# A change to a kernel

A Trainium2 kernel in Tile. Each change is traced through the code before it is run; then its result is given, and at the end why.

## The inputs

From the reference program:

~~~python
D_MODEL = 1024
BATCH = 1
SEQ = 256
DEPTH = 2
CHUNK = 64
N_A_LAYERS = DEPTH // 2
N_B_LAYERS = DEPTH - N_A_LAYERS
GMLP_BLOCK = 128
GMLP_WIDTH = D_MODEL
GMLP_GROUPS = 8
GMLP_GROUP_DIM = GMLP_WIDTH // GMLP_GROUPS
N_HEADS = 16
HEAD_DIM = D_MODEL // N_HEADS
LEFT_CHUNKS = 8
BAND = (LEFT_CHUNKS + 1) * CHUNK
PAD = LEFT_CHUNKS * CHUNK
REL_CLIP = 128
REL_SIZE = 2 * REL_CLIP + 1
D_FF = ((8 * D_MODEL // 3 + 127) // 128) * 128
CONV_WIDTH = 3
EPS = 1e-6
NEG_INF = -1e30
PLE_DIM = 256
SB_HEADS = 8
SB_HEAD_DIM = 64
SB_WIDTH = SB_HEADS * SB_HEAD_DIM
RW_HEADS = 8
RW_HEAD_DIM = 64
RW_WIDTH = RW_HEADS * RW_HEAD_DIM
RW_DECAY_LORA = 64
RW_AAA_LORA = 64
RW_GATE_LORA = 160
RW_GN_EPS = 64e-5
RW_IN = 3 * RW_WIDTH + RW_DECAY_LORA + RW_AAA_LORA + RW_GATE_LORA
HYB_IN = 3 * SB_WIDTH + RW_IN
HYB_OUT = SB_WIDTH + RW_WIDTH
MLA_HEADS = 16
MLA_NOPE = 64
MLA_ROPE = 32
MLA_V = 64
MLA_Q_RANK = 384
MLA_KV_RANK = 256
MLA_DOWN = MLA_Q_RANK + MLA_KV_RANK + MLA_ROPE
def setup_inputs(seed=0):
    out = dict(first_inputs(seed))
    for name, value in second_inputs(seed + 1).items():
        if name != "x":
            out[name + "_2"] = value
    return out
def setup_inputs(seed=0):
    import zlib
    import numpy as np
    out = dict(_drawn_inputs(seed))
    spreads = {}
    factors = {'a_v_norm_g': 5.007,
     'a_b_s': 7.592,
     'kv_norm_g': 8.0,
     'b_norm_g': 8.0,
     'f_conv_b': 5.26,
     'ffn_conv_b_2': 8.0,
     'ple_gate_norm_2': 5.866,
     'rw_a0_2': 4.227,
     'rw_k_k_2': 2.999,
     'rw_ln_w_2': 3.168,
     'rw_ln_b_2': 8.0,
     'mla_q_norm_2': 8.0,
     'mla_kv_norm_2': 5.198}
    for name, (base, spread) in spreads.items():
        noise = np.random.default_rng([zlib.crc32(name.encode()), seed]).standard_normal(out[name].shape)
        drawn = base * np.exp(spread * noise) if base else spread * noise
        out[name] = __import__('jax').numpy.asarray(drawn.astype(out[name].dtype))
    for name, factor in factors.items():
        out[name] = (out[name] * factor).astype(out[name].dtype)
    return out
~~~

## The kernel

This version passes the check below. Parts that the changes do not touch are left out, as marked.

~~~python
import math
from collections import deque
from contextlib import ExitStack, contextmanager
import numpy as np
import concourse.bass as bass
import concourse.tile as tile
from concourse import mybir
F32 = mybir.dt.float32
F32R = mybir.dt.float32r
I32 = mybir.dt.int32
AF = mybir.ActivationFunctionType
ALU = mybir.AluOpType
AX = mybir.AxisListType
E = mybir.EngineType
NOSYNC = mybir.DependencyInfo(mybir.DependencyClass.NoSync, mybir.DependencyReason.DATA)
PSUM = bass.MemoryType.PSUM
P = 128
S = 256
D = 1024
KD = D // P
FF = 2816
KF = FF // P
CT = 8
HT = 2
LOOK = 2
NEG = -1e30
# ... lines 27 to 49 left out
def _shape_consts():
# ... lines 51 to 55 left out
    diag = np.where(i[None, :] <= i[:, None], 0.0, NEG).astype(f)
# ... lines 57 to 75 left out
    km = np.zeros((P, P), f)
# ... lines 77 to 80 left out
    cols = np.zeros((P, 8), f)
    cols[:, 0] = inv[i % 16]
    for e, (c0, s0) in enumerate(((64, 96), (32, 0))):
        ph, a, one = np.zeros(P), np.zeros(P), np.ones(P)
        ph[c0:c0 + 32] = math.pi / 2
        a[c0:c0 + 32] = 1.0
        a[s0:s0 + 32] = sgn
        one[c0:c0 + 32] = 0.0
        one[s0:s0 + 32] = 0.0
        cols[:, 1 + 3 * e], cols[:, 2 + 3 * e], cols[:, 3 + 3 * e] = ph, a, one
    c["rope"] = cols
    return c
CONSTS = _shape_consts()
CGROUP = {
    "c0": ["ident", "ones", "hones"],
# ... lines 96 to 101 stand in the diff
class Sums:
    def __init__(self, net, tag="sqa"):
        self.net, self.tag, self.acc = net, tag, None
    def add(self, h, scale=1.0):
        net = self.net
        sq = net.t(net.sp, [P, S], self.tag if self.acc is None else "sq")
        net.nc.scalar.activation(sq, h, AF.Square, scale=scale)
        if self.acc is not None:
            a2 = net.t(net.sp, [P, S], self.tag)
            net.nc.vector.tensor_tensor(a2, self.acc, sq, ALU.add)
            sq = a2
        self.acc = sq
    def total(self, ps):
        for t in range(2):
            self.net.mm(ps[:, t:t + 1], self.acc[:, t * P:t * P + P], self.net.cst["ones"][:, 0:1])
    def mean(self, dim):
        net = self.net
        ps = net.pa([P, 2])
        self.total(ps)
        x = net.t(net.sp, [P, 2], "msq")
# ... lines 122 to 134 stand in the diff
        self.dg = self.net.diag(self.rT)
    def spread(self):
        self.rb = self.net.bcast(dg=self.dg)
    def pair(self):
        return self.rb.unsqueeze(1).to_broadcast([P, 2, S])
class Last:
    def __init__(self, net, p):
        self.net, self.p, self.sq, self.n = net, p, [], 0
        self.hg = net.t(p, [P, KD, S], "hg", bufs=1)
        self.ps = net.po([P, 2])
# ... lines 145 to 170 stand in the diff
            net.mm(ps, net.cst["ones"], dg[:, t])
            for k in range(2):
                o = net.t(self.p, [P, KD // 2, P], "out", bufs=4)
                ks = slice(k * KD // 2, (k + 1) * KD // 2)
                v.tensor_tensor(o, self.hg[:, ks, t * P:t * P + P], ps.unsqueeze(1).to_broadcast([P, KD // 2, P]), ALU.mult)
                (net.nc.sync, net.nc.scalar)[k].dma_start(out=out[:, ks, t], in_=o)
class Hidden:
    def __init__(self, net, p):
        self.net, self.p, self.H, self.pr = net, p, [], None
# ... lines 180 to 191 left out
    def last(self, x, y):
        self.product(x, y)
        self.high()
        self.low()
class Embed:
    def __init__(self, net, l, p):
        self.net, self.l, self.p = net, l, p
        pt = net.t(p, [P, 2, S], "ple_p", bufs=1)
        net.nc.sync.dma_start(out=pt, in_=net.d["p"][l])
        self.X = [net.split_plain(pt[:, k]) for k in range(2)]
        self.E, self.sums = [], Sums(net, "sqb")
    def step(self, i):
        net = self.net
# ... lines 205 to 223 left out
class Net:
# ... lines 225 to 233 left out
        self.raw = pool("raw", 4)
        self.whp = pool("whp", 3)
        self.wlp = pool("wlp", 3)
        self.sp = pool("sp", 2)
        self.xp = pool("xp", KD)
        self.side = 0
        self.psg = pool("psg", 3, space=PSUM)
# ... lines 241 to 246 left out
        self.cst = {}
# ... lines 248 to 251 left out
    def t(self, pool, shape, tag, dt=F32, **k):
        return pool.tile(shape, dt, tag=tag, name=self.uid(tag), **k)
    def pg(self, shape=(P, 512)):
        return self.t(self.psg, list(shape), "g")
    def ps(self, shape):
        return self.t(self.pss, list(shape), "s")
    def pt(self, shape):
        return self.t(self.pst, list(shape), "t")
    def po(self, shape):
        return self.t(self.pso, list(shape), "o")
    def pa(self, shape=(P, 512)):
        self.turn ^= 1
        return (self.ps if self.turn else self.pt)(shape)
    def mm(self, out, lhsT, rhs, start=True, stop=True):
        self.nc.tensor.matmul(out, lhsT=lhsT, rhs=rhs, start=start, stop=stop, skip_group_check=True)
# ... lines 267 to 275 left out
    def col(self, name, idx=(0,), j=0):
        o = VOFF[name, idx] + j
        return self.vec[:, o:o + 1]
    def cols(self, name, idx=(0,), n=KD):
        o = VOFF[name, idx]
        return self.vec[:, o:o + n]
    def _chunk(self, c):
# ... lines 283 to 285 left out
        raw = self.t(self.raw, [P, CT * P], "raw")
# ... lines 287 to 289 left out
        parts = [slice(o, o + n) for o in range(0, CT * P, n)]
# ... lines 291 to 296 left out
    def after(self, ins):
        if self.fence is not None:
            self.tc.add_manual_dep(ins.ins, self.fence.ins.name, NOSYNC, reason="order")
    def w(self, name, idx, k0, cols, n=1):
        i = len(self.spec)
        c, o = divmod(i, CT)
        assert o + n <= CT
        for k in range(c, c + 1 + LOOK):
            self._chunk(k)
        for k in range(n):
            self.spec.append((name, idx, k0, cols(k) if callable(cols) else cols))
        hi, lo = self.chunks[c]
        return hi[:, o * P:(o + n) * P], lo[:, o * P:(o + n) * P]
    def gemm_tile(self, X, ps, name, idx, cols, first=True, k0=0, ks=None, n=None):
        n = n or len(X)
        for k in range(*(ks or (0, n))):
            xh, xl = X[k]
            wh, wl = self.w(name, idx, k0 + k * P, cols)
            self.mm(ps, wh, xh, start=first and k == 0, stop=False)
            self.mm(ps, wh, xl, start=False, stop=False)
            self.mm(ps, wl, xh, start=False, stop=k == n - 1)
    def gemm_pair(self, X, ps, name, idx, parts, late=False, mid=None):
        n = len(X)
        for ks in ((0, n - 1), (n - 1, n)) if late else ((0, n),):
            for j, cols in enumerate(parts):
                if mid and j:
                    mid()
# ... lines 324 to 334 stand in the diff
                self.mm(ps2[t], xl[:, ts], wh, start=False, stop=False)
                self.mm(ps2[t], xh[:, ts], wl, start=False, stop=k == n - 1)
    @contextmanager
    def phase(self, name, xbufs=1):
        self.side ^= 1
        with self.tc.tile_pool(name=name, bufs=2, side="right" if self.side else "left", reuse_waits="tile") as p:
            self.p, self.xbufs = p, xbufs
            yield p
    def xtile(self, own=True):
        if own:
            return [self.t(self.p, [P, S], n, F32R, bufs=self.xbufs) for n in ("xh", "xl")]
        return [self.t(self.xp, [P, S], n, F32R) for n in ("xh", "xl")]
    def split(self, h, gain, own=True):
        xh, xl = self.xtile(own)
        self.nc.scalar.activation(xh, h, AF.Copy, scale=gain)
        self.nc.vector.scalar_tensor_tensor(xl, h, gain, xh.bitcast(F32), ALU.mult, ALU.subtract)
        return xh, xl
    def enter(self, gains):
        n = Norm(self, gains)
        n.scale()
        n.spread()
        return n.X, n.rT, n.rb
    def split_plain(self, src, xh=None, xl=None):
        if xh is None:
            xh, xl = self.xtile()
# ... lines 360 to 362 left out
    def newton(self, x, n, out=None, alone=False):
        v, sp = self.nc.vector, self.sp
# ... lines 365 to 374 left out
        for k in range(3):
            v.scalar_tensor_tensor(a, y, -0.5, y, ALU.mult, ALU.mult)
            v.tensor_tensor(b, a, x, ALU.mult)
            last = v.scalar_tensor_tensor(ys[k], b, 1.5, y, ALU.add, ALU.mult)
# ... lines 379 to 382 left out
    def stats(self, tiles, dim):
        sums = Sums(self)
        for h in tiles:
            sums.add(h)
        rT = self.newton(sums.mean(dim), 2)
        return rT, self.bcast(rT)
    def diag(self, rT):
        dg = self.t(self.sp, [P, 2, P], "dg")
        for t in range(2):
            self.nc.vector.tensor_scalar(dg[:, t], self.cst["ident"], rT[:, t:t + 1], None, ALU.mult)
        return dg
    def bcast(self, rT=None, dg=None):
        dg = self.diag(rT) if dg is None else dg
        ps = self.pa([P, S])
        self.mm(ps, self.cst["ones"], dg.rearrange("p a b -> p (a b)"))
        rb = self.t(self.sp, [P, S], "rb", bufs=3)
        self.nc.scalar.copy(rb, ps)
        return rb
    def add_h(self, i, ps):
        self.nc.vector.tensor_tensor(self.h[i], ps, self.h[i], ALU.add)
    def proj_residual(self, X, name, idx, tiles=range(KD), late=False):
        if late:
            ps = self.pg([P, 2, S])
            self.gemm_pair(X, ps, name, idx, [((i * P, P),) for i in tiles[0:2]], late=True)
            for j in range(2):
                self.add_h(tiles[j], ps[:, j])
            tiles = tiles[2:]
        for i in tiles:
            ps = self.pg([P, S])
            self.gemm_tile(X, ps, name, idx, ((i * P, P),))
            self.add_h(i, ps)
# ... lines 414 to 426 left out
    def gmlp(self):
        nc, d = self.nc, self.d
        v, a = nc.vector, nc.scalar
        nm = Norm(self, self.cols("a_norm_g"), 2)
        X = nm.X
        with self.phase("gmlp", 8) as p, self.pe_order():
# ... lines 433 to 458 left out
            x2 = self.t(p, [P, 2], "vms2")
# ... lines 460 to 489 left out
            def gate(*groups):
                for g in groups:
                    s2 = self.t(p, [P, S], "gs2")
                    v.tensor_tensor(s2, M[g], U[g], ALU.mult)
                    G.append(self.split_plain(s2))
# ... lines 495 to 500 left out
            up(6, 1)
            gate(4, 5)
            mix(6)
# ... lines 504 to 574 stand in the diff
                r = slice(64 * e, 64 * e + 64)
                if b == 0:
                    self.mm(po[r], vh[e][0], wts[e][:, 0:256], stop=False)
# ... lines 578 to 584 stand in the diff
            tile = {}
            plan = {(0, 1): [lambda: self.tc.keep_in_program_order(self.nc.scalar.preload_act_table(func))], (0, 13): [nm.scale], (1, 11): [nm.spread]}
            def put(i, n, f, j):
                plan.setdefault((i, n), []).append(lambda: f(j, tile[j]))
# ... lines 589 to 591 left out
            for i in range(3, KF):
                for n, f in zip((0, 1, 9), stages):
                    put(i, n, f, i - 1)
            for i in range(KF):
                tile[i] = self.pg([P, 2, S])
                cols = [(((j * KF + i) * P, P),) for j in range(2)]
                for n, (j, k) in enumerate(steps if i else sorted(steps, key=lambda x: x[1] == KD - 1)):
                    for f in plan.get((i, n), ()):
                        f()
                    self.gemm_tile(nm.X, tile[i][:, j], name, (l,), cols[j], first=j == 0, ks=(k, k + 1))
                extra(i)
            ps = self.pg([P, S])
            for k in range(KF):
                if k < 3:
                    stages[k](KF - 1, tile[KF - 1])
# ... lines 607 to 612 stand in the diff
    def ffn1(self, l):
        nc = self.nc
        v, a = nc.vector, nc.scalar
        nm = Norm(self, self.cols("f_norm_g", (l,)))
        with self.phase(f"ffn1_{l}") as p:
            pads = [self.t(p, [P, 2, S + 2], f"pad{i}", bufs=1) for i in range(3)]
            for t in pads:
                nc.gpsimd.memset(t[:, :, 0:2], 0.0)
            hid = Hidden(self, p)
            C = {}
            def scaled(i, ps):
                v.tensor_tensor(pads[i % 3][:, :, 2:], ps, nm.pair(), ALU.mult)
                if i > 1:
                    hid.product(*C.pop(i - 1))
            def conv(i, ps):
                if i == 1:
                    hid.product(*C.pop(0))
                cc, pad = [], pads[i % 3]
                cw = lambda k, j: self.col("f_conv_w", (l, k), j * KF + i)
                for j in (1, 0):
                    c0 = self.t(p, [P, S], "c0", bufs=3)
# ... lines 634 to 649 left out
    def between(self, step):
        v, sp, B = self.nc.vector, self.sp, self.btw
# ... lines 652 to 654 left out
            self.tc.keep_in_program_order(v.tensor_tensor(g, gf, self.cols("attn_norm_2", (0,)), ALU.mult))
# ... lines 656 to 661 left out
        if step == 1:
            ps = self.pa([P, 4])
            for k in range(2):
                B["sums"][k].total(ps[:, 2 * k:2 * k + 2])
            x = self.t(sp, [P, 4], "msq4", bufs=1)
            y = self.t(sp, [P, 2], "msq")
            v.tensor_scalar(x[:, 0:2], ps[:, 0:2], 1.0 / D, EPS, ALU.mult, ALU.add)
            v.tensor_scalar(y, x[:, 0:2], EPS, None, ALU.mult)
            v.scalar_tensor_tensor(x[:, 2:4], ps[:, 2:4], 1.0 / D, y, ALU.mult, ALU.add)
            B["r"] = self.newton(x, 4, alone=True)
            B["rT"] = B["r"][:, 2:4]
            B["dg"] = self.diag(B["rT"])
        if step == 2:
            B["rb"] = self.bcast(dg=B["dg"])
        if step == 3:
# ... lines 677 to 683 stand in the diff
        with self.phase(f"ffn2_{l}", 2) as p:
            pads = [self.t(p, [P, 2, S + 2], f"pad{i}", bufs=1) for i in range(3)]
            for t in pads:
                nc.gpsimd.memset(t[:, 1, 0:2], 0.0)
            hid = Hidden(self, p)
            C = {}
            def scaled(i, ps):
                v.tensor_tensor(pads[i % 3][:, :, 2:], ps, nm.pair(), ALU.mult)
                if i > 1:
                    hid.product(C.pop(i - 1), pads[(i - 1) % 3][:, 0, 2:])
            def conv(i, ps):
                if i == 1:
                    hid.product(C.pop(0), pads[0][:, 0, 2:])
                pad = pads[i % 3]
                cw = lambda k: self.col("ffn_conv_w_2", (l, k), i)
                c0 = self.t(p, [P, S], "c0", bufs=3)
                a.activation(c0, pad[:, 1, 2:], AF.Identity, bias=self.col("ffn_conv_b_2", (l,), i), scale=cw(2))
                hid.high()
                c1 = self.t(p, [P, S], "c1", bufs=3)
                v.scalar_tensor_tensor(c1, pad[:, 1, 1:S + 1], cw(1), c0, ALU.mult, ALU.add)
                C[i] = self.t(p, [P, S], "c2", bufs=3)
                v.scalar_tensor_tensor(C[i], pad[:, 1, 0:S], cw(0), c1, ALU.mult, ALU.add)
            def act(i, ps):
                hid.low()
                ge = self.t(p, [P, S], "sg")
                a.activation(ge, C[i], AF.Gelu)
# ... lines 710 to 716 stand in the diff
                if last:
                    last.write()
# ... lines 719 to 725 stand in the diff
            return ps
        def gate(i, n, ps):
            z = self.t(p, [P, 2, S], "ple_z")[:, 0:n]
            v.tensor_tensor(z, ps, nm.pair()[:, 0:n], ALU.mult)
            th = self.t(p, [P, 2, S], "ple_t")[:, 0:n]
            a.activation(th, z, AF.Tanh, scale=0.5)
            ge = self.t(p, [P, 2, S], "ple_g")[:, 0:n]
            v.scalar_tensor_tensor(ge, th, 1.0, E[i // 2][:, i % 2:i % 2 + n], ALU.add, ALU.mult)
# ... lines 734 to 739 stand in the diff
        second = product(2, 2)
        nm.spread()
        gate(0, 2, first)
        gate(2, 2, second)
# ... lines 744 to 750 stand in the diff
        v, a, g = nc.vector, nc.scalar, nc.gpsimd
        self.between(0)
        with self.phase("hyb") as p:
            self.hybrid_body(p, self.btw["X"])
    def hybrid_body(self, p, X):
        nc, d, cst = self.nc, self.d, self.cst
        v, a, g = nc.vector, nc.scalar, nc.gpsimd
        self.load_consts(p, "c1")
        NTM, NST, NB2 = 10, 5, 18
        f1 = lambda dt=F32: self.t(p, [P, S], "f1", dt, bufs=20)
        tm = lambda *sh: self.t(p, list(sh) or [P, S], "tm", bufs=NTM)
        b2 = lambda *sh: self.t(p, [P, *sh], "b2", bufs=NB2)
        st = lambda: self.t(p, [P, 384], "st", bufs=NST)
# ... lines 764 to 777 left out
        pads = [one(f"rpad{i}", P, 2, S + 1) for i in range(2)]
# ... lines 779 to 784 left out
        E = one("E", P, 4, 4, 65)
# ... lines 786 to 795 left out
        R = dict(kx={}, rx={}, vx={}, gl={}, qa={}, kv={}, kr={}, vr={}, ENL={}, TA={}, KP={}, KR={}, BK={}, GR={}, GB={},
                 MA={}, Y={}, Y2={}, Z={}, W={}, G1={}, BG={}, bo={}, BV={}, BT={}, ST={}, YC={}, OB={}, out={}, ps={}, ps2={})
        cnt = [0]
        def mixed(step, *parts):
            n, key = len(parts), parts[0][0]
# ... lines 801 to 803 left out
                self.gemm_tile(X, R["ps"][key][:, step], "hyb_w_in_2", (0,), parts[step][1], first=step == 0)
# ... lines 805 to 807 left out
            v.tensor_tensor(pad[:, 0:n, 1:], R["ps"][key], self.btw["rb"].unsqueeze(1).to_broadcast([P, n, S]), ALU.mult)
# ... lines 809 to 958 left out
            v.tensor_tensor(R["W"][q], ps, bc8(f"lev{l}"), ALU.mult)
# ... lines 960 to 968 left out
        def val(j):
            ps = self.pa([P, 4, 2, 64])
            x = R["vx"][j]
            for c in range(4):
                cs = slice(c * 64, c * 64 + 64)
                self.mm(ps[64:128, c, 0], x[0:64, cs], cst["ident"][0:64, 0:64])
                self.mm(ps[0:64, c, 1], x[64:128, cs], cst["ident"][64:128, 64:128])
            a.copy(SV[64:128, j, :, 0], ps[64:128, :, 0])
            a.copy(SV[0:64, j, :, 1], ps[0:64, :, 1])
            ps = self.pa([P, S])
            self.mm(ps, cst["bones"], R["KP"][j])
            R["bo"][j] = f1()
            v.tensor_tensor(R["bo"][j], ps, x, ALU.mult)
# ... lines 982 to 1092 left out
            v.scalar_tensor_tensor(q, ps, 0.125, self.btw["rb"], ALU.mult, ALU.mult)
# ... lines 1094 to 1118 left out
        def sz(j, e):
# ... lines 1120 to 1122 left out
            th = st()
            a.activation(th, ps, AF.Tanh, scale=0.5)
            sg = th
            v.scalar_tensor_tensor(sg, th, 1.0, cst["sbmask"], ALU.add, ALU.mult)
            b = st()
# ... lines 1128 to 1130 left out
            v.tensor_tensor_scan(ex[:, 130:386], b[:, 128:384], b[:, 128:384], 1.0, ALU.mult, ALU.bypass)
            w = sg
            v.tensor_tensor(w[:, 0:128], sg[:, 0:128], ex[:, 0:128], ALU.mult)
            v.tensor_tensor(w[:, 128:384], sg[:, 128:384], ex[:, 129:385], ALU.mult)
# ... lines 1135 to 1143 stand in the diff
            X = dict(enumerate(OA)) if ks[1] == 4 else OA + [R["OB"][k] for k in range(4)]
            self.gemm_tile(X, R["out"][q][:, j], "hyb_w_out_2", (0,), (((2 * q + j) * P, P),), first=j == 0, ks=ks, n=KD)
        def pp(q, j):
            out(q, j, (0, 4))
# ... lines 1148 to 1158 stand in the diff
        for t in range(n):
            self.nc.tensor.transpose(ps[:, t * P:t * P + P], r[:, t * 8:t * 8 + 8], self.cst["ident"])
        o = self.t(p, [8, 2 * P], "rows", bufs=1)[:, 0:n * P]
        self.nc.scalar.copy(o, ps)
        return o
# ... lines 1164 to 1284 stand in the diff
            self.gmlp()
        if "f0" in stages:
            self.ffn1(0)
        if "att" in stages:
            self.attention_block1()
        if "f1" in stages:
# ... lines 1291 to 1300 stand in the diff
            for i in range(KD):
                self.nc.sync.dma_start(out=self.d["out"][:, i * S:i * S + S], in_=self.h[i])
def pack_weights(inputs, spec, nchunks):
    wall = np.zeros((nchunks, P, CT, P), np.float32)
    for i, (name, idx, k0, pieces) in enumerate(spec):
# ... lines 1306 to 1308 left out
        for j in idx:
            w = w[j]
        c, o = divmod(i, CT)
        at = 0
        for c0, n in pieces:
# ... lines 1314 to 1317 left out
def pack_inputs(inputs):
# ... lines 1319 to 1322 left out
    for name, idx, n in VECS:
# ... lines 1324 to 1336 left out
    dg = inputs["b_rel_bias"][0][:, np.clip(q - k, -128, 128) + 128]
    of = inputs["b_rel_bias"][0][:, np.clip(q + P - k, -128, 128) + 128]
# ... lines 1339 to 1347 left out
def build(nc, inputs, stages=None, nchunks=NCH):
# ... lines 1349 to 1370 left out
~~~

## The check

Each version is built for the chip and then run in the instruction-level simulator with its race detector on. The run must end, and the outputs must be finite and agree with the reference within bounds. A version can fail by a data race, a semaphore race, a deadlock, NaN or inf, wrong values, a read of memory that it has not written, or a refusal by the build. The simulator fills memory that was never written with NaN and refuses most reads of bytes that still belong to an earlier tile. Tile gives a tile its slot at its first write; tiles of one tag take their slots in the order in which the code first writes them, while other ready work may be reordered; a deadlock over slots is found when the kernel is built.

## Change 1, to the kernel above

~~~diff
--- before.py
+++ after.py
@@ -96,6 +96,21 @@
     "c1": ["sbmask", "anti", "bones", "sel", "reset", "gmask", "amask", "eye64", "lev4", "lev5"],
     "c2": ["causal", "kmap", "rope"],
 }
+ATT_ORDER = """
+val.0.0 val.0.1 val.0.2 val.0.3 val.0.4 val.0.5 val.0.6 val.0.7 val.1.0 ns val.1.1 val.1.2 val.1.3 val.1.4 val.1.5
+val.1.6 nb val.1.7 vev.0 vev.1 xq k.0 q.0 s.0.0 s.0.1 t.0.0 t.0.1 pv.0 k.1 q.1 s.1.0 s.1.1 t.1.0 t.1.1 pv.1 k.2 q.2
+s.2.0 s.2.1 t.2.0 t.2.1 pv.2 k.3 q.3 s.3.0 s.3.1 t.3.0 t.3.1 pv.3 k.4 q.4 s.4.0 s.4.1 t.4.0 t.4.1 pv.4 k.5 q.5 s.5.0
+s.5.1 t.5.0 t.5.1 pv.5 k.6 q.6 s.6.0 s.6.1 t.6.0 t.6.1 pv.6 k.7 q.7 s.7.0 s.7.1 t.7.0 t.7.1 pv.7 oa.0 ob.0 oa.1 ob.1
+oa.2 ob.2 oa.3 ob.3 oa.4 ob.4 oa.5 ob.5 oa.6 ob.6 oa.7 ob.7
+"""
+MLA_ORDER = """
+dn.0.0.0.7 dn.0.1.0.7 dn.0.0.7.8 dn.0.1.7.8 ns dn.1.0 dn.1.1.0.5 nb ev.0 xkv dn.1.1.5.8 ev.1 dn.2.0 nkv dn.2.1 val.0.0
+val.0.1 ev.2 xq vev.0 bkv val.1.0 val.1.1 nq vev.1 kr bq k.0 q.0.0 q.0.1 s.0.0 s.0.1 t.0.0 t.0.1 pv.0 k.1 q.1.0 q.1.1
+s.1.0 s.1.1 t.1.0 t.1.1 pv.1 k.2 q.2.0 q.2.1 s.2.0 s.2.1 t.2.0 t.2.1 pv.2 k.3 q.3.0 q.3.1 s.3.0 s.3.1 t.3.0 t.3.1 pv.3
+k.4 q.4.0 q.4.1 s.4.0 s.4.1 t.4.0 t.4.1 pv.4 k.5 q.5.0 q.5.1 s.5.0 s.5.1 t.5.0 t.5.1 pv.5 k.6 q.6.0 q.6.1 s.6.0 s.6.1
+t.6.0 t.6.1 pv.6 k.7 q.7.0 q.7.1 s.7.0 s.7.1 t.7.0 t.7.1 pv.7 oa.0 ob.0 oa.1 ob.1 oa.2 ob.2 oa.3 ob.3 oa.4 ob.4 oa.5
+ob.5 oa.6 ob.6 oa.7 ob.7
+"""
 HYB_ORDER = """
 kx.0.0 btw.1 kx.0.1 btw.2 kx.0.2 kx.1.0 kx.1.1 kx.1.2 wal.0 wal.1 wal.2 rx.0.0 rx.0.1 rx.0.2 kn.0 kn.1 kn.2 kn.3 rx.1.0 rx.1.1 rx.1.2 lora_.0 lora_.1 knf vx.0.0 vx.0.1 vx.0.2 lora_.2 lora_.3 prep.0 prep.1 vx.1.0 vx.1.1 vx.1.2 prep.2 gp.0 gl.0 gl.2 prep.3 gp.1 qa.0 am.0 gp.2 qa.1 gp.3 am.1 invl qa.2 val.0 val.1 bv.0 qa.3 val.2 val.3 bv.1 kv.0.0 kv.0.1 kv.0.2 invc kv.0.3 kv.0.4 kv.0.5 kv.0.6 kv.0.7 bt.0.0 bt.1.0 bt.0.1 bt.1.1 invs jk.0 kv.1.0 jk.1 kv.1.1 jk.2 jk.3 kv.1.2 lw_.4.0 sz.0.0 lw_.4.1 kv.1.3 ly.0 sz.0.1 ly.1 kv.1.4 lz.0 sz.1.0 lz.1 kv.1.5 lw_.5.0 sz.1.1 lw_.5.1 kv.1.6 lz.0 kv.1.7 lz.1 btw.3 gt.0 ck.0 jv.0 ct.0 jv.1 gt.1 cs_.0 gt.2 cy.0 ck.1 sp.0 ct.1 sz.2.0 cs_.1 sz.2.1 cy.1 ck.2 sp.1 ct.2 sz.3.0 cs_.2 gn.0 sz.3.1 cy.2 ck.3 gv.0 sp.2 ct.3 gvf.0 gt.3 sp.3 cy.3 ob.0.0 pp.0.0 gn.1 pp.0.1 gv.1 ob.1.0 pp.1.0 pp.1.1 pp.2.0 gvf.1 pp.2.1 ob.0.1 ob.1.1 pf.0.0 pf.0.1 pf.1.0 pf.1.1 pf.2.0 pf.2.1 pf.3.0.0 pf.3.1.0
 """
@@ -122,13 +137,13 @@
         net.nc.vector.tensor_scalar(x, ps, 1.0 / dim, EPS, ALU.mult, ALU.add)
         return x
 class Norm:
-    def __init__(self, net, gains, n=KD):
-        self.net, self.gains, self.sums, self.X = net, gains, Sums(net), []
+    def __init__(self, net, gains, n=KD, own=False):
+        self.net, self.gains, self.own, self.sums, self.X = net, gains, own, Sums(net), []
         self.take(0, n)
     def take(self, i0, i1):
         for i in range(i0, i1):
             h = self.net.h[i]
-            self.X.append(self.net.split(h, self.gains[:, i:i + 1], False))
+            self.X.append(self.net.split(h, self.gains[:, i:i + 1], self.own))
             self.sums.add(h)
     def scale(self):
         self.rT = self.net.newton(self.sums.mean(D), 2)
@@ -145,26 +160,31 @@
     def add(self, i, n):
         net = self.net
         h = net.hh[i // HT][:, i % HT:i % HT + n]
-        sq = net.t(self.p, [P, 2, S], "hsq")[:, 0:n]
+        sq = net.t(self.p, [P, 2, S], "hsq", bufs=4)[:, 0:n]
         net.nc.scalar.activation(sq, h, AF.Square)
         self.sq += [sq[:, j] for j in range(n)]
         for j in range(n):
             net.nc.scalar.activation(self.hg[:, i + j], h[:, j], AF.Copy, scale=net.col("final_norm_2", (), i + j))
-    def total(self):
+    def total(self, n):
         net = self.net
-        for x in self.sq:
+        for x in self.sq[self.n:n]:
             for t in range(2):
                 net.mm(self.ps[:, t:t + 1], x[:, t * P:t * P + P], net.cst["ones"][:, 0:1], start=self.n + t == 0,
                        stop=self.n == KD - 1)
             self.n += 1
-        self.sq = []
     def write(self):
         net = self.net
         v = net.nc.vector
-        self.total()
+        self.total(KD)
         x = net.t(net.sp, [P, 2], "msq")
         v.tensor_scalar(x, self.ps, 1.0 / D, EPS, ALU.mult, ALU.add)
-        dg = net.diag(net.newton(x, 2))
+        y, z, w, r = (net.t(net.sp, [P, 2], f"nwy2_{k}") for k in (0, 1, 2, 0))
+        net.nc.scalar.activation(y, x, AF.Sqrt)
+        v.reciprocal(z, y)
+        v.scalar_tensor_tensor(w, z, -0.5, z, ALU.mult, ALU.mult)
+        v.tensor_tensor(w, w, x, ALU.mult)
+        v.scalar_tensor_tensor(r, w, 1.5, z, ALU.add, ALU.mult)
+        dg = net.diag(r)
         out = net.d["out"].rearrange("p (i t s) -> p i t s", i=KD, t=2)
         for t in range(2):
             ps = net.pa([P, P])
@@ -324,11 +344,11 @@
                 self.gemm_tile(X, ps[:, j], name, idx, cols, first=j == 0, ks=ks)
     def pe_order(self):
         return self.tc.manual_schedule(engines={E.PE})
-    def gemm_rows(self, X, ps2, name, idx, c0, ks=None, n=None):
+    def gemm_rows(self, X, ps2, name, idx, c0, ks=None, n=None, cols=lambda c0, j: ((c0 + j * P, P),)):
         n = n or len(X)
         for k in range(*(ks or (0, n))):
             xh, xl = X[k]
-            wh, wl = self.w(name, idx, k * P, lambda j: ((c0 + j * P, P),), 4)
+            wh, wl = self.w(name, idx, k * P, lambda j: cols(c0, j), 4)
             for t in range(2):
                 ts = slice(t * P, t * P + P)
                 self.mm(ps2[t], xh[:, ts], wh, start=k == 0, stop=False)
@@ -504,71 +524,98 @@
             up(7, 1)
             gate(6, 7)
             self.proj_residual(G, "a_w_out", (0,), late=True)
+    def steps(self, order, env):
+        with self.pe_order():
+            for step in order.split():
+                name, *args = step.split(".")
+                env[name](*(int(x) for x in args))
+    def value_steps(self, p, X, name, idx, cols, scale):
+        vv = [self.t(p, [P, D], "vv") for _ in range(2)]
+        ps2 = {}
+        def val(hf, k):
+            if k == 0:
+                ps2[hf] = [self.pg() for _ in range(2)]
+            self.align(4)
+            self.gemm_rows(dict(enumerate(X)), ps2[hf], name, idx, hf, (k, k + 1), cols=cols)
+        def vev(hf):
+            for t in range(2):
+                self.nc.scalar.activation(vv[t][:, hf * 512:hf * 512 + 512], ps2[hf][t], AF.Copy, scale=scale()[:, t:t + 1])
+        return vv, val, vev
+    def head_steps(self, p, parts, vv, name, idx):
+        nc = self.nc
+        v, a = nc.vector, nc.scalar
+        W, WT, O, out = {}, {}, [], {}
+        def s(i, e):
+            q, k, bias = parts(i, e)
+            ps = self.ps([P, 384])
+            self.mm(ps[:, 0:128], q[:, 0:P], k[:, 0:P])
+            self.mm(ps[:, 128:384], q[:, P:S], k)
+            s_ = self.t(p, [P, 384], "s", bufs=3)
+            m = self.t(p, [P, 2], "m", bufs=4)
+            x = self.t(p, [P, 384], "e", bufs=3)
+            l = self.t(p, [P, 2], "l", bufs=4)
+            blocks = (slice(0, 128), slice(128, 384))
+            for j, c in enumerate(blocks):
+                v.tensor_tensor_reduce(s_[:, c], ps[:, c], bias[:, c], -1.0, 3e38, ALU.add, ALU.min, m[:, j:j + 1])
+            for j, c in enumerate(blocks):
+                a.activation(x[:, c], s_[:, c], AF.Exp, bias=m[:, j:j + 1], scale=-1.0, accum_out=l[:, j:j + 1])
+            rl = self.t(p, [P, 2], "rl", bufs=4)
+            v.reciprocal(rl, l)
+            pn = self.t(p, [P, 384], "pn", bufs=4)
+            v.tensor_scalar(pn[:, 0:128], x[:, 0:128], rl[:, 0:1], None, ALU.mult)
+            a.activation(pn[:, 128:384], x[:, 128:384], AF.Copy, scale=rl[:, 1:2])
+            W[i, e] = pn
+        def t(i, e):
+            WT[i, e] = self.turned(p, W[i, e], (0, 1, 2), "wt", 4)
+        def pv(i):
+            self.pv_heads([WT[i, e] for e in range(2)],
+                          [[x[:, i * P + 64 * e:i * P + 64 * e + 64] for x in vv] for e in range(2)], O)
+        def oa(i):
+            out[i] = self.pg([P, S])
+            self.gemm_tile(dict(enumerate(O)), out[i], name, idx, ((i * P, P),), ks=(0, KD - 2), n=KD)
+        def ob(i):
+            self.gemm_tile(O, out[i], name, idx, ((i * P, P),), ks=(KD - 2, KD))
+            self.add_h(i, out[i])
+        return dict(s=s, t=t, pv=pv, oa=oa, ob=ob)
     def attention_block1(self):
         nc, d = self.nc, self.d
         v, a = nc.vector, nc.scalar
-        Xk, rT, rb = self.enter(self.cols("kv_norm_g", ()))
+        nm = Norm(self, self.cols("kv_norm_g", ()))
         with self.phase("att1", 16) as p:
-            vv = [self.t(p, [P, D], "vv") for _ in range(2)]
-            for hf in range(2):
-                ps2 = [self.pg() for _ in range(2)]
-                self.gemm_rows(Xk, ps2, "w_kv", (), D + hf * 512)
-                for t in range(2):
-                    a.activation(vv[t][:, hf * 512:hf * 512 + 512], ps2[t], AF.Copy, scale=rT[:, t:t + 1])
-            bg = self.cols("b_norm_g")
-            Xq = [self.split(h, bg[:, i:i + 1]) for i, h in enumerate(self.h)]
-            O = []
-            bias = None
-            for i in range(KD):
+            vv, val, vev = self.value_steps(p, nm.X, "w_kv", (), lambda hf, j: ((D + hf * 512 + j * P, P),), lambda: nm.rT)
+            Xq, K, Q, B = [], {}, {}, {}
+            def xq():
+                bg = self.cols("b_norm_g")
+                for i, h in enumerate(self.h):
+                    Xq.append(self.split(h, bg[:, i:i + 1]))
+            def k(i):
                 ps = self.pg([P, S])
-                self.gemm_tile(Xk, ps, "w_kv", (), ((i * P, P),))
-                k = self.t(p, [P, S], "k", bufs=3)
-                v.tensor_tensor(k, ps, rb, ALU.mult)
+                self.gemm_tile(nm.X, ps, "w_kv", (), ((i * P, P),))
+                K[i] = self.t(p, [P, S], "k", bufs=3)
+                v.tensor_tensor(K[i], ps, nm.rb, ALU.mult)
+            def q(i):
                 ps = self.pg([P, S])
                 self.gemm_tile(Xq, ps, "b_w_q", (0,), ((i * P, P),))
-                q = self.t(p, [P, S], "q", bufs=3)
-                v.scalar_tensor_tensor(q, ps, 0.125, rb, ALU.mult, ALU.mult)
+                Q[i] = self.t(p, [P, S], "q", bufs=3)
+                v.scalar_tensor_tensor(Q[i], ps, 0.125, nm.rb, ALU.mult, ALU.mult)
                 if i % 2 == 0:
-                    bias = self.t(p, [P, 4, 384], "bias")
-                    nc.gpsimd.dma_start(out=bias, in_=d["bias"][i // 2])
-                    for s in (0, 256):
-                        nc.gpsimd.memset(bias[0:64, :, s + 64:s + 128], NEG)
-                W = [self.softmax_head(p, q[r], k[r], bias[:, 2 * (i % 2) + e])
-                     for e, r in enumerate((slice(0, 64), slice(64, 128)))]
-                self.pv_heads(p, W, [[x[:, i * P + 64 * e:i * P + 64 * e + 64] for x in vv] for e in range(2)],
-                              O, (0, 1, 2), "wt", 4)
-            self.proj_residual(O, "b_w_o", (0,))
-    def softmax_head(self, p, q, k, bias):
-        nc = self.nc
-        v, a = nc.vector, nc.scalar
-        ps = self.ps([P, 384])
-        self.mm(ps[:, 0:128], q[:, 0:P], k[:, 0:P])
-        self.mm(ps[:, 128:384], q[:, P:S], k)
-        s = self.t(p, [P, 384], "s", bufs=3)
-        m = self.t(p, [P, 2], "m", bufs=4)
-        e = self.t(p, [P, 384], "e", bufs=3)
-        l = self.t(p, [P, 2], "l", bufs=4)
-        parts = (slice(0, 128), slice(128, 384))
-        for i, c in enumerate(parts):
-            v.tensor_tensor_reduce(s[:, c], ps[:, c], bias[:, c], -1.0, 3e38, ALU.add, ALU.min, m[:, i:i + 1])
-        for i, c in enumerate(parts):
-            a.activation(e[:, c], s[:, c], AF.Exp, bias=m[:, i:i + 1], scale=-1.0, accum_out=l[:, i:i + 1])
-        rl = self.t(p, [P, 2], "rl", bufs=4)
-        v.reciprocal(rl, l)
-        pn = self.t(p, [P, 384], "pn", bufs=4)
-        v.tensor_scalar(pn[:, 0:128], e[:, 0:128], rl[:, 0:1], None, ALU.mult)
-        a.activation(pn[:, 128:384], e[:, 128:384], AF.Copy, scale=rl[:, 1:2])
-        return pn
-    def pv_heads(self, p, W, vh, O, order, tag, bufs, out=(None, None)):
-        nc = self.nc
-        wts = []
-        for w in W:
-            pt = self.pt([P, 384])
-            for b, s in enumerate(order):
-                nc.tensor.transpose(pt[:, b * P:b * P + P], w[:, s * P:s * P + P], self.cst["ident"])
-            wt = self.t(p, [P, 384], tag, bufs=bufs)
-            nc.scalar.copy(wt, pt)
-            wts.append(wt)
+                    B[i] = B[i + 1] = self.t(p, [P, 4, 384], "bias")
+                    nc.gpsimd.dma_start(out=B[i], in_=d["bias"][i // 2])
+                    for c in (0, 256):
+                        nc.gpsimd.memset(B[i][0:64, :, c + 64:c + 128], NEG)
+            def parts(i, e):
+                r = slice(64 * e, 64 * e + 64)
+                return Q[i][r], K[i][r], B[i][:, 2 * (i % 2) + e]
+            env = dict(val=val, vev=vev, xq=xq, k=k, q=q, ns=nm.scale, nb=nm.spread)
+            self.steps(ATT_ORDER, env | self.head_steps(p, parts, vv, "b_w_o", (0,)))
+    def turned(self, p, w, order, tag, bufs):
+        pt = self.pt([P, 384])
+        for b, s in enumerate(order):
+            self.nc.tensor.transpose(pt[:, b * P:b * P + P], w[:, s * P:s * P + P], self.cst["ident"])
+        wt = self.t(p, [P, 384], tag, bufs=bufs)
+        self.nc.scalar.copy(wt, pt)
+        return wt
+    def pv_heads(self, wts, vh, O, out=(None, None)):
         po = self.po([P, S])
         for b in range(2):
             for e in range(2):
@@ -578,7 +625,7 @@
                 else:
                     self.mm(po[r, P:S], vh[e][1], wts[e][:, 256:384], start=False)
         O.append(self.split_plain(po, *out))
-    def gated_layer(self, nm, hid, name, l, down, stages, last, func, engines, extra=lambda i: None):
+    def gated_layer(self, nm, hid, name, l, down, stages, last, func, engines, extra=lambda i: None, late=lambda: None):
         scaled, conv, act = stages
         steps = [(j, k) for j in range(2) for k in range(KD)]
         with self.tc.manual_schedule(engines=engines):
@@ -607,6 +654,7 @@
                 elif k == 3:
                     last()
                 self.gemm_tile(hid.H, ps, *down, ((0, P),), ks=(k, k + 1), n=KF)
+        late()
         with self.pe_order():
             self.add_h(0, ps)
             self.proj_residual(hid.H, *down, range(1, KD))
@@ -677,7 +725,7 @@
             rb1 = self.bcast(B["r"][:, 0:2])
             for i in range(KD):
                 v.scalar_tensor_tensor(self.h[i], self.h[i], gf[:, i:i + 1], rb1, ALU.mult, ALU.mult)
-    def ffn2(self, l):
+    def ffn2(self, l, late=lambda p: None):
         nc = self.nc
         v, a = nc.vector, nc.scalar
         nm = Norm(self, self.cols("ffn_norm_2", (l,)))
@@ -710,7 +758,7 @@
                 C[i] = ge
             emb = Embed(self, l, p)
             self.gated_layer(nm, hid, "ffn_w_in_2", l, ("ffn_w_out_2", (l,)), (scaled, conv, act),
-                             lambda: hid.last(C.pop(KF - 1), pads[(KF - 1) % 3][:, 0, 2:]), AF.Gelu, {E.PE}, emb.step)
+                             lambda: hid.last(C.pop(KF - 1), pads[(KF - 1) % 3][:, 0, 2:]), AF.Gelu, {E.PE}, emb.step, lambda: late(p))
             with self.pe_order():
                 last = Last(self, p) if l else None
                 self.ple(l, emb.E, p, last)
@@ -719,7 +767,7 @@
     def ple(self, l, E, p, last=None):
         nc = self.nc
         v, a = nc.vector, nc.scalar
-        nm = Norm(self, self.cols("ple_gate_norm_2", (l,)))
+        nm = Norm(self, self.cols("ple_gate_norm_2", (l,)), own=True)
         def product(i, n):
             ps = self.pg([P, n, S])
             self.gemm_pair(nm.X, ps, "ple_w_gate_2", (l,), [(((i + j) * P, P),) for j in range(n)], late=i == 0)
@@ -734,6 +782,8 @@
             h = self.hh[i // HT][:, i % HT:i % HT + n]
             v.tensor_tensor(h, h, ge, ALU.add)
             if last:
+                if i == KD - 1:
+                    self.tc.keep_in_program_order(a.preload_act_table(AF.Sqrt))
                 last.add(i, n)
         first = product(0, 2)
         nm.scale()
@@ -744,7 +794,7 @@
         for i, n in ((4, 2), (6, 1), (7, 1)):
             ps = product(i, n)
             if last:
-                last.total()
+                last.total(i - 2)
             gate(i, n, ps)
     def hybrid(self):
         nc, d, cst = self.nc, self.d, self.cst
@@ -1135,9 +1185,9 @@
             R["ST"][j, e] = w
         OA = []
         def sp(j):
-            self.pv_heads(p, [R["ST"][j, e] for e in range(2)],
+            self.pv_heads([self.turned(p, R["ST"][j, e], (0, 2, 1), "st", NST) for e in range(2)],
                           [[R["vr"][t][:, j * P + 64 * e:j * P + 64 * e + 64] for t in (1, 0)] for e in range(2)],
-                          OA, (0, 2, 1), "st", NST, (f1(F32R), f1(F32R)))
+                          OA, (f1(F32R), f1(F32R)))
         def out(q, j, ks):
             if (j, ks[0]) == (0, 0):
                 R["out"][q] = self.pg([P, 2, S])
@@ -1148,11 +1198,7 @@
         def pf(q, j, k0=4):
             out(q, j, (k0, KD))
             self.add_h(2 * q + j, R["out"][q][:, j])
-        env = dict(locals())
-        with self.pe_order():
-            for step in HYB_ORDER.split():
-                name, *args = step.split(".")
-                env[name](*(int(x) for x in args))
+        self.steps(HYB_ORDER, dict(locals()))
     def rows(self, p, r):
         n = r.shape[1] // 8
         ps = self.pa([8, n * P])
@@ -1164,121 +1210,121 @@
     def align(self, n):
         while len(self.spec) % n:
             self.w(None, None, 0, ())
-    def mla(self):
-        X, rT, rb = self.enter(self.cols("attn_norm_2", (1,)))
-        with self.phase("mla", 13) as p:
-            self.mla_body(p, X, rb)
-    def mla_body(self, p, X, rb):
+    def rope_tables(self, p, tmp):
         nc, d, cst = self.nc, self.d, self.cst
-        v, a, g = nc.vector, nc.scalar, nc.gpsimd
+        v, a = nc.vector, nc.scalar
         self.load_consts(p, "c2")
-        pi = self.t(p, [P, S], "pos", I32, bufs=1)
-        a.dma_start(out=pi, in_=d["pos"].partition_broadcast(P))
-        pf = self.t(p, [P, S], "posf", bufs=1)
+        new = lambda tag, dt=F32: self.t(tmp, [P, S], tag, dt)
+        pi = new("ra", I32)
+        nc.sync.dma_start(out=pi, in_=d["pos"].partition_broadcast(P))
+        pf = new("rb_")
         v.tensor_copy(pf, pi)
         rc = cst["rope"]
-        ang = self.t(p, [P, S], "ang", bufs=1)
+        ang = new("rc")
         v.tensor_scalar(ang, pf, rc[:, 0:1], None, ALU.mult)
-        kf = self.t(p, [P, S], "kf", bufs=1)
+        kf = new("rb_")
         v.tensor_scalar(kf, ang, 1.0 / (2 * math.pi), None, ALU.mult)
-        ki = self.t(p, [P, S], "ki", I32, bufs=1)
+        ki = new("ra", I32)
         v.tensor_copy(ki, kf)
-        kf2 = self.t(p, [P, S], "kf2", bufs=1)
+        kf2 = new("rd")
         v.tensor_copy(kf2, ki)
         C1 = 6.28125
         C2 = 0.0019350051879882812
         C3 = 2 * math.pi - C1 - C2
         r0 = ang
-        for ci, cc in enumerate((C1, C2, C3)):
-            r1 = self.t(p, [P, S], f"red{ci}", bufs=1)
+        for cc in (C1, C2, C3):
+            r1 = new("rc")
             v.scalar_tensor_tensor(r1, kf2, -cc, r0, ALU.mult, ALU.add)
             r0 = r1
-        tabs = []
+        self.tabs = []
         for e in range(2):
-            x = self.t(p, [P, S], "rx0")
+            x = new("ra")
             v.tensor_scalar(x, r0, rc[:, 1 + 3 * e:2 + 3 * e], None, ALU.add)
             for cmp, sg in ((ALU.is_gt, -1.0), (ALU.is_lt, 1.0)):
-                m = self.t(p, [P, S], "rxm")
+                m = new("rb_")
                 v.tensor_scalar(m, x, -sg * math.pi, sg * 2 * math.pi, cmp, ALU.mult)
-                x2 = self.t(p, [P, S], "rx1")
+                x2 = new("ra")
                 v.tensor_tensor(x2, x, m, ALU.add)
                 x = x2
-            y = self.t(p, [P, S], "rx2")
+            y = new("rb_")
             v.tensor_scalar(y, x, 3.1415925, -3.1415925, ALU.min, ALU.max)
-            s = self.t(p, [P, S], "rx3")
+            s = new("rd")
             a.activation(s, y, AF.Sin)
             t = self.t(p, [P, S], f"tab{e}", bufs=1)
             v.tensor_scalar(t, s, rc[:, 2 + 3 * e:3 + 3 * e], rc[:, 3 + 3 * e:4 + 3 * e], ALU.mult, ALU.add)
-            tabs.append(t)
+            self.tabs.append(t)
+    def mla(self):
+        nm = Norm(self, self.cols("attn_norm_2", (1,)))
+        with self.phase("mla", 13) as p:
+            self.mla_body(p, nm)
+    def mla_body(self, p, nm):
+        nc, cst, tabs = self.nc, self.cst, self.tabs
+        v, a = nc.vector, nc.scalar
         swap = lambda c: ((c + 16, 16), (c, 16))
-        def down(tag, *parts):
-            ps = self.pg([P, 2, S])
-            for i, pieces in enumerate(parts):
-                self.gemm_tile(X, ps[:, i], "mla_w_down_2", (0,), pieces, first=i == 0)
-            c = self.t(p, [P, 2, S], tag, bufs=1)
-            v.tensor_tensor(c, ps, rb.unsqueeze(1).to_broadcast([P, 2, S]), ALU.mult)
-            return c[:, 0], c[:, 1]
-        def latent(c, gain):
-            gs = self.cols(gain, n=len(c))
-            out = [self.split(x, gs[:, i:i + 1]) for i, x in enumerate(c)]
-            rT, rb = self.stats(c, P * len(c))
-            return out, rT, rb
-        ckv = down("ckv", *(((384 + j * P, P),) for j in range(2)))
-        cq = down("cq", *(((j * P, P),) for j in range(2)))
-        cq2, kro = down("ckr", ((2 * P, P),), swap(640) + ((640, 32), (-1, 64)))
-        Xkv, rkT, rkb = latent(ckv, "mla_kv_norm_2")
-        Xq, rqT, rqb = latent((*cq, cq2), "mla_q_norm_2")
-        km = self.t(p, [64, S], "km", bufs=1)
-        v.tensor_tensor(km, kro[0:64], tabs[1][0:64], ALU.mult)
-        psk = self.pa([P, S])
-        self.mm(psk, cst["kmap"][0:64], km)
-        krot = self.t(p, [P, S], "krot", bufs=1)
-        a.copy(krot, psk)
-        tq = []
-        for e in range(2):
-            t = self.t(p, [P, S], f"tq{e}", bufs=1)
-            v.scalar_tensor_tensor(t, tabs[e], 1.0 / math.sqrt(96.0), rqb, ALU.mult, ALU.mult)
-            tq.append(t)
-        vv = [self.t(p, [P, D], "vv") for _ in range(2)]
-        self.align(4)
-        for hf in range(2):
-            ps2 = [self.pg() for _ in range(2)]
-            n = len(Xkv)
-            for k, (xh, xl) in enumerate(Xkv):
-                wh, wl = self.w("mla_w_ukv_2", (0,), k * P,
-                                lambda j: tuple(((8 * hf + 2 * j + u) * P + 64, 64) for u in range(2)), 4)
-                for t in range(2):
-                    ts = slice(t * P, t * P + P)
-                    self.mm(ps2[t], xh[:, ts], wh, start=k == 0, stop=False)
-                    self.mm(ps2[t], xl[:, ts], wh, start=False, stop=False)
-                    self.mm(ps2[t], xh[:, ts], wl, start=False, stop=k == n - 1)
-            for t in range(2):
-                a.activation(vv[t][:, hf * 512:hf * 512 + 512], ps2[t], AF.Copy, scale=rkT[:, t:t + 1])
-        O = []
-        for i in range(KD):
+        R = {}
+        DOWN = [[((384 + j * P, P),) for j in range(2)], [((j * P, P),) for j in range(2)],
+                [swap(640) + ((640, 32), (-1, 64)), ((2 * P, P),)]]
+        Xkv, Xq, Q = [], [], {}
+        def dn(q, j, k0=0, k1=KD):
+            if (j, k0) == (0, 0):
+                R["dn", q] = self.pg([P, 2, S])
+            self.gemm_tile(nm.X, R["dn", q][:, j], "mla_w_down_2", (0,), DOWN[q][j], first=j == 0, ks=(k0, k1))
+        def ev(q):
+            c = self.t(p, [P, 2, S], f"c{q}", bufs=1)
+            v.tensor_tensor(c, R["dn", q], nm.pair(), ALU.mult)
+            R["c", q] = [c[:, 0], c[:, 1]]
+        def parts(c, gain, X):
+            gs, sums = self.cols(gain, n=len(c)), Sums(self)
+            for i, x in enumerate(c):
+                X.append(self.split(x, gs[:, i:i + 1]))
+                sums.add(x)
+            return sums
+        def xkv():
+            R["skv"] = parts(R["c", 0], "mla_kv_norm_2", Xkv)
+        def xq():
+            R["sq"] = parts([*R["c", 1], R["c", 2][1]], "mla_q_norm_2", Xq)
+            R["km"] = self.t(p, [64, S], "km", bufs=1)
+            v.tensor_tensor(R["km"], R["c", 2][0][0:64], tabs[1][0:64], ALU.mult)
+        def nkv():
+            R["rkT"] = self.newton(R["skv"].mean(256), 2)
+            R["dkv"] = self.diag(R["rkT"])
+        def nq():
+            R["dq"] = self.diag(self.newton(R["sq"].mean(384), 2))
+        def bkv():
+            R["rkb"] = self.bcast(dg=R["dkv"])
+        def bq():
+            rqb = self.bcast(dg=R["dq"])
+            R["tq"] = [self.t(p, [P, S], f"tq{e}", bufs=1) for e in range(2)]
+            for e in range(2):
+                v.scalar_tensor_tensor(R["tq"][e], tabs[e], 1.0 / math.sqrt(96.0), rqb, ALU.mult, ALU.mult)
+        ks = [[self.t(p, [P, S], "kh", bufs=6) for _ in range(3)] for _ in range(2)]
+        def kr():
+            psk = self.po([P, S])
+            self.mm(psk, cst["kmap"][0:64], R["km"])
+            for k in range(3):
+                for e in range(2):
+                    r2 = slice(64 - 64 * e, 128 - 64 * e)
+                    a.copy(ks[e][k][r2], psk[r2])
+        def k(i):
             ps = self.pg([P, S])
             self.gemm_tile(Xkv, ps, "mla_w_ukv_2", (0,), ((2 * i * P, 64), ((2 * i + 1) * P, 64)))
-            kh = []
             for e in range(2):
                 r = slice(64 * e, 64 * e + 64)
-                r2 = slice(64 - 64 * e, 128 - 64 * e)
-                k = self.t(p, [P, S], "kh", bufs=4)
-                v.tensor_tensor(k[r], ps[r], rkb[r], ALU.mult)
-                g.tensor_copy(k[r2], krot[r2])
-                kh.append(k)
-            W = []
-            for e in range(2):
-                h = 2 * i + e
-                ps = self.pg([P, S])
-                n0, r0_ = ((h * 96, 64),), ((h * 96 + 64, 32),)
-                sw = swap(h * 96 + 64)
-                self.gemm_tile(Xq, ps, "mla_w_uq_2", (0,), n0 + r0_ + sw if e == 0 else sw + r0_ + n0)
-                q = self.t(p, [P, S], "qh", bufs=4)
-                v.tensor_tensor(q, ps, tq[e], ALU.mult)
-                W.append(self.softmax_head(p, q, kh[e], cst["causal"]))
-            self.pv_heads(p, W, [[x[:, i * P + 64 * e:i * P + 64 * e + 64] for x in vv] for e in range(2)],
-                          O, (0, 1, 2), "wt", 4)
-        self.proj_residual(O, "mla_w_o_2", (0,))
+                v.tensor_tensor(ks[e][i % 3][r], ps[r], R["rkb"][r], ALU.mult)
+        def q(i, e):
+            h = 2 * i + e
+            ps = self.pg([P, S])
+            n0, r0, sw = ((h * 96, 64),), ((h * 96 + 64, 32),), swap(h * 96 + 64)
+            self.gemm_tile(Xq, ps, "mla_w_uq_2", (0,), n0 + r0 + sw if e == 0 else sw + r0 + n0)
+            Q[i, e] = self.t(p, [P, S], "qh", bufs=4)
+            v.tensor_tensor(Q[i, e], ps, R["tq"][e], ALU.mult)
+        vv, val, vev = self.value_steps(
+            p, Xkv, "mla_w_ukv_2", (0,),
+            lambda hf, j: tuple(((8 * hf + 2 * j + u) * P + 64, 64) for u in range(2)), lambda: R["rkT"])
+        env = dict(dn=dn, ev=ev, xkv=xkv, xq=xq, nkv=nkv, nq=nq, bkv=bkv, bq=bq, kr=kr, k=k, q=q, val=val, vev=vev,
+                   ns=nm.scale, nb=nm.spread)
+        heads = self.head_steps(p, lambda i, e: (Q[i, e], ks[e][i % 3], cst["causal"]), vv, "mla_w_o_2", (0,))
+        self.steps(MLA_ORDER, env | heads)
     def run(self, stages=("gmlp", "f0", "att", "f1", "hyb", "g0", "mla", "g1")):
         self.begin()
         if "gmlp" in stages:
@@ -1291,10 +1337,16 @@
             self.ffn1(1)
         if "hyb" in stages:
             self.hybrid()
+        rope = ExitStack()
+        if "mla" in stages:
+            rp = rope.enter_context(self.tc.tile_pool(name="rope", bufs=1, side="right" if self.side else "left"))
         if "g0" in stages:
-            self.ffn2(0)
+            self.ffn2(0, lambda p: self.rope_tables(rp, p))
         if "mla" in stages:
+            if "g0" not in stages:
+                self.rope_tables(rp, rp)
             self.mla()
+        rope.close()
         if "g1" in stages:
             self.ffn2(1)
         if "raw" in stages:
~~~

### Trace

1. Hunks in order.
- `ATT_ORDER`, `MLA_ORDER`: new step strings.
- `Norm`: an `own` flag picks the phase pool or `xp` for "xh", "xl".
- `Last`: "hsq" gets 4 slots; `total(n)` runs from `self.n`; `write` uses Sqrt, `reciprocal` and one Newton step on "nwy2_0..2".
- `gemm_rows`: a `cols` argument.
- `steps`, `value_steps`, `head_steps`, `attention_block1`, `turned`, `pv_heads`: PE in manual order; pools `psg`, `pss`, `pst`, `pso`; tags "vv", "k", "q", "bias", "pn", "wt", "xh".
- `gated_layer`, `ffn2`: a `late` hook.
- `ple`: `own=True`, a Sqrt preload, `last.total(i - 2)`.
- Hybrid `sp`: calls `turned`.
- `rope_tables`: temporaries in "ra", "rb_", "rc", "rd"; tables in a "rope" pool.
- `mla_body`: six "kh" tiles, `kr` through `po`, `DOWN[2]` reordered.
- `run`: lifetime of the "rope" pool.

2. `Last` slots. `add` is called with (0,2), (2,2), (4,2), (6,1), (7,1): five "hsq" tiles, four slots. `total(2)` at i=4 reads entries 0,1 (tile 1), `total(4)` at i=6 tile 2, `total(5)` at i=7 entry 4, `total(8)` entries 5,6,7. Tile 5 needs tile 1's slot, freed by `total(2)`, which lies earlier in PE order. `start=self.n + t == 0` fires once; column 1's first matmul finds its bit clear and overwrites, the single-start idiom of the Trainium skill, "PSUM — Partial Sum Buffer". Each entry is summed once.

3. `write`. "nwy2_0" holds `y` and `r` in two slots of `sp`; `y` is released after `reciprocal`. Arithmetic: w = -0.5·z²·x, r = (w+1.5)·z, a Newton step for 1/√x. The Trainium skill, "ScalarE: Activation LUTs", warns of a 65536 ULP sqrt budget, relative 0.8 %; one step gives 1.5·(0.008)² ≈ 1e-4 at worst, and the measured 58 ULP is far smaller.

4. Does `own=True` starve "xh" in `ffn2`? `self.phase(f"ffn2_{l}", 2)` sets `xbufs = 2`. `xtile(own)` then returns `self.t(self.p, [P, S], n, F32R, bufs=self.xbufs)` for "xh" and "xl": two slots per tag in that pool. `ple` is called inside the `with self.phase(...)` block, so `self.p` and `self.xbufs` are still these. `Embed` takes the two slots first with `split_plain(pt[:, k]) for k in range(2)`; they free after the last embed product.

5. The new path: `Norm(..., own=True)` has `n=KD`, so `take(0, 8)` calls `split(h, gain, True)` eight times: eight "xh" and eight "xl" tiles against two slots each. Before the change `False` sent them to `self.xp = pool("xp", KD)`, eight slots. Run by hand:
- X[0] takes slot a, X[1] slot b, once the embed tiles release.
- X[2]'s write `activation(xh, h, AF.Copy, scale=gain)` needs X[0]'s slot, as the tag is first written in code order.
- X[0] releases after all its readers: `product(0, 2)`, `product(2, 2)`, `product(4, 2)`, `product(6, 1)`, `product(7, 1)`, each calling `gemm_pair(nm.X, ...)` over all eight k.
- `product(0, 2)` has `late=True`: ks (0,7) for j=0 issues k=0,1,2,...; the k=2 matmul `mm(ps, wh, xh)` reads X[2].
- Under `self.pe_order()` that matmul precedes j=1's k=0 read of X[0] and every later product.

So X[2]'s write waits on X[0]'s release, the release waits on matmuls behind the k=2 matmul, and that matmul waits on X[2]'s write. Could reordering escape? All k=0 matmuls would have to run first: five PSUM tiles open together from `psg`, which has three slots, and a tile frees only after `gate` reads the finished sum, needing X[7]. The cycle holds on every schedule, for l=0 and l=1. No hunk raises the 2: the line `with self.phase(f"ffn2_{l}", 2) as p:` is printed outside the diff.

6. Attention values. `align(4)` precedes each 4-wide fetch, so `o + n <= CT` holds. `dict(enumerate(X))` has 8 entries, n=8, `stop` at k=7. `psg`: val.0.0 takes two slots, val.1.0 asks two more; `ps2[1][0]` gets the third, `ps2[1][1]` waits for `vev.0`. `vev.0` reads `nm.rT`, produced by `ns`, whose `total` matmuls come after val.1.0 in `ATT_ORDER` under manual PE order. val.1.0's t=1 matmul waits on a slot, the slot on `vev.0`, `vev.0` on `newton`, `newton` on the `ns` matmuls behind val.1.0 on PE. With `pool("psg", 3, ...)` this is a second cycle, provided manual order pins PE as written; it lies earlier in the program than step 5.

7. Attention "xh": 8 Xq plus 8 O equals the phase's 16. `oa(i)` covers k=0..5 with n=8, `ob(i)` k=6,7 with `stop` at 7; `first and k == 0` is false there. One `psg` tile at a time. `B[i+1]` aliases `B[i]`; the DMA and memsets precede the first `s`. Those counts balance.

8. Rope temporaries, two slots per tag. "ra": pi, ki, then x, x2, x2 for each e: each write reads at most the previous tile of the tag, so one slot is free. "rc": ang, r1, r1, r1; `kf` reads ang before the second r1 needs its slot; the last r1 stays live through both e with no later "rc" tile. "rd": kf2, s, s; kf2 releases after the third reduction. "rb_": each m is read by the next x2 only. No cycle. Four tags × 2 × 1024 B adds 8 KiB, plus 2 KiB for the tables and 2,080 B for the "c2" constants; the pool total cannot be formed from the printed lines.

9. MLA. "xh": 2 + 3 + 8 = 13, matching the phase. `R["c",2][0]` is now the rope block and `[1]` the third q latent, as `DOWN[2]` orders them and `xq` reads them. `psg`: dn0, dn1, dn2 fill three slots; dn0 frees at ev.0, dn1 at ev.1, so val.0.0 finds two. val.1.0 finds dn2's slot and `ps2[0]`, freed by vev.0, whose `nkv` precedes it on PE. "sqa": skv's sum is live until `nkv`, which comes before `xq`. `kr` writes `r2` of all six "kh" tiles, `k(i)` writes `r`, so all 128 partitions exist before s.0.0; at i=3 `ks[e][0][r]` is rewritten after s.0.e by the tracked WAR edge. dn.0.1.7.8 accumulates onto bits set by dn.0.1.0.7, with one start per bank.

10. Hybrid `sp`: the two `turned` calls now precede the `f1` allocations; slots are given at first write, and that order is as before: wt copies, then `split_plain`.

11. Weighing. Step 5 gives a slot cycle certain on every schedule: eight live "xh" tiles against two slots. Step 6 gives an earlier cycle over `psg`, resting on the manual PE order. Both are deadlocks over slots, found at build. An SBUF overflow from step 8 is possible but not shown, and ranks below. The build should report a deadlock before any simulation.

Verdict before the run: it deadlocks (chance of passing: 3 in 100).

### Result

The version deadlocked.

~~~text
DeadlockException: Deadlock detected!
Tile bias923_4442 (needed by I-4443, InstDMACopy from kernel.py::603) is waiting for a slot of tag 'bias' of pool 'att1' (bufs=2); all of that tag's slots are held by bias797_3958, bias860_4200.
Tile g746_3753 (needed by I-3763, InstMatmult from kernel.py::286) is waiting for a slot of tag 'g' of pool 'psg' (bufs=3); all of that tag's slots are held by g731_3678, g732_3679, g745_3752.
Tile whi761_3799 (needed by I-3802, InstActivation from kernel.py::314) is waiting for a slot of tag 'whi' of pool 'whp' (bufs=3); all of that tag's slots are held by whi740_3717, whi743_3735, whi748_3755.
Tile raw793_3926 (needed by I-3929, InstDMACopy from kernel.py::312) is waiting for a slot of tag 'raw' of pool 'raw' (bufs=4); all of that tag's slots are held by raw760_3798, raw763_3816, raw766_3834, raw788_3893.
If the tiles on a line above must be live at the same time, raise bufs= for their tag or give some of them another tag.
  line 1419, in kernel: arrays = build(nc, inputs)
  line 1407, in build: with tile.TileContext(nc) as tc:
~~~

## Trying a fix

Step 6 found this: g746_3753 is the second tile of half 1; tag 'g' (bufs=3) is held by likely half 0's g731_3678, g732_3679 and half 1's g745_3752. A repair must put `ns` before `val.1.0`. Step 5's hidden "xh" cycle needs `ple` back in `xp`.

~~~diff
--- before.py
+++ after.py
@@ -98,5 +98,5 @@
 }
 ATT_ORDER = """
-val.0.0 val.0.1 val.0.2 val.0.3 val.0.4 val.0.5 val.0.6 val.0.7 val.1.0 ns val.1.1 val.1.2 val.1.3 val.1.4 val.1.5
+val.0.0 val.0.1 val.0.2 val.0.3 val.0.4 val.0.5 val.0.6 val.0.7 ns val.1.0 val.1.1 val.1.2 val.1.3 val.1.4 val.1.5
 val.1.6 nb val.1.7 vev.0 vev.1 xq k.0 q.0 s.0.0 s.0.1 t.0.0 t.0.1 pv.0 k.1 q.1 s.1.0 s.1.1 t.1.0 t.1.1 pv.1 k.2 q.2
 s.2.0 s.2.1 t.2.0 t.2.1 pv.2 k.3 q.3 s.3.0 s.3.1 t.3.0 t.3.1 pv.3 k.4 q.4 s.4.0 s.4.1 t.4.0 t.4.1 pv.4 k.5 q.5 s.5.0
@@ -768,5 +768,5 @@
         nc = self.nc
         v, a = nc.vector, nc.scalar
-        nm = Norm(self, self.cols("ple_gate_norm_2", (l,)), own=True)
+        nm = Norm(self, self.cols("ple_gate_norm_2", (l,)))
         def product(i, n):
             ps = self.pg([P, n, S])
~~~

With `ns` ahead of `val.1.0`, `vev.0` needs only finished PE work and frees two `psg` slots for half 1. The `ple` operands return to the eight `xp` slots, which held them in the passing version, and no SBUF is added for them. Still open are the space taken by four "hsq" slots and the rope tiles, the new rope pool's placement, and a fault later in the MLA order; its `psg` count balances by hand, so a pass is more likely than not. Chance of passing: 77 in 100.

The patched version passed the check.

The run confirms that both edits together pass the check; it tested neither alone, so the "xh" hunk is not proven, and the patched version was not run on a chip. The patch cures the fault. "A repair must put `ns` before `val.1.0`" is too strong: a fourth `psg` slot would also break this cycle, if PSUM has room for it, which the left-out pool lines do not show. Nor is "needs `ple` back in `xp`" true: eight slots in place of the 2 in `self.phase(f"ffn2_{l}", 2)` would also hold the eight operands, if SBUF has room. Given up are `own=True` and running `ns` behind `val.1.0`.

## Why change 1 failed

The deciding rule comes from the code and the message: a tag cannot have more live tiles than `bufs`, and a fixed PE order may not place a slot's release behind the matmul that needs it. In the earlier kernel the same allocation was safe because `enter` issued the matmuls behind `rT` before the value matmuls, and `attention_block1` set no manual PE order. By the code, the same rule governs "xh" in `ple`, which `False` had kept in `xp`.

On a chip. The build stops while the instructions are being ordered, so no program exists and nothing reaches a chip.

The trace in hindsight. Step 6 decided it, and the message settles the step's proviso that manual order pins PE. Step 11 leaned first on step 5's "xh" cycle; the message does not list it, and it was not run alone. The patched version no longer has it, since `ple` uses `xp` again. Steps 4 and 7 rested on left-out lines of `Embed.step` and `split_plain`. Step 8's space doubt was not what stopped the build; the patched version passes with those temporaries unchanged.

To carry over. When a change fixes PE order by hand and moves a producer such as `nm.scale` among the matmuls, count the live tiles per tag against `bufs`, and check that the reader freeing each slot depends on no matmul queued after the one waiting for it. Recount likewise when tiles move to a pool with another `bufs`.
